# A change to a kernel

A Trainium2 kernel in Tile. Each change is traced through the code before it is run; then its result is given, and at the end why.

## The inputs

From the reference program:

~~~python
D_MODEL = 1024
BATCH = 1
SEQ = 256
DEPTH = 1
MIX_WIDTH = D_MODEL
MOBA_WIDTH = MIX_WIDTH // 2
MOBA_HEAD_DIM = 64
MOBA_HEADS = MOBA_WIDTH // MOBA_HEAD_DIM
MOBA_BLOCK = 256
MOBA_TOPK = 3
QUERY_CHUNK = 128
GDN_WIDTH = MIX_WIDTH - MOBA_WIDTH
GDN_HEAD_DIM = 128
GDN_HEADS = GDN_WIDTH // GDN_HEAD_DIM
GDN_CONV = 4
GDN_CHUNK = 64
IN_SPLITS = (MOBA_WIDTH,) * 4 + (GDN_WIDTH,) * 4 + (GDN_HEADS, GDN_HEADS)
IN_WIDTH = sum(IN_SPLITS)
RMS_EPS = 1e-6
NEG_INF = -1e30
kernel_name = "hymba_moba_gated_deltanet_sandwich"
_drawn_inputs = setup_inputs
def setup_inputs(seed: int = 0) -> dict:
    key = jax.random.key(seed)
    ks = jax.random.split(key, 9)
    f32 = jnp.float32
    x = jax.random.normal(ks[0], (BATCH, SEQ, D_MODEL), f32)
    norm_pre_w = 1.0 + 0.05 * jax.random.normal(ks[1], (DEPTH, D_MODEL), f32)
    w_in = jax.random.normal(ks[2], (DEPTH, D_MODEL, IN_WIDTH), f32) * D_MODEL ** -0.5
    conv_w = jax.random.normal(ks[3], (DEPTH, GDN_CONV, 3 * GDN_WIDTH), f32) * GDN_CONV ** -0.5
    a_log = jnp.log(jax.random.uniform(ks[4], (DEPTH, GDN_HEADS), f32, minval=1.0, maxval=16.0))
    dt = jnp.exp(jax.random.uniform(ks[5], (DEPTH, GDN_HEADS), f32,
                                    minval=math.log(1e-3), maxval=math.log(1e-1)))
    dt_bias = dt + jnp.log(-jnp.expm1(-dt))
    gdn_norm_w = 1.0 + 0.05 * jax.random.normal(ks[6], (DEPTH, GDN_HEAD_DIM), f32)
    w_out = jax.random.normal(ks[7], (DEPTH, MIX_WIDTH, D_MODEL), f32) * MIX_WIDTH ** -0.5
    norm_post_w = 1.0 + 0.05 * jax.random.normal(ks[8], (DEPTH, D_MODEL), f32)
    return {"x": x, "norm_pre_w": norm_pre_w, "w_in": w_in, "conv_w": conv_w,
            "a_log": a_log, "dt_bias": dt_bias, "gdn_norm_w": gdn_norm_w,
            "w_out": w_out, "norm_post_w": norm_post_w}
def setup_inputs(seed=0):
    import zlib
    import numpy as np
    out = dict(_drawn_inputs(seed))
    spreads = {}
    factors = {}
    for name, (base, spread) in spreads.items():
        noise = np.random.default_rng([zlib.crc32(name.encode()), seed]).standard_normal(out[name].shape)
        drawn = base * np.exp(spread * noise) if base else spread * noise
        out[name] = __import__('jax').numpy.asarray(drawn.astype(out[name].dtype))
    for name, factor in factors.items():
        out[name] = (out[name] * factor).astype(out[name].dtype)
    return out
~~~

## The kernel

This version passes the check below. Parts that the changes do not touch are left out, as marked.

~~~python
from contextlib import ExitStack
import concourse.bass as bass
import concourse.tile as tile
from concourse import mybir
from concourse._compat import with_exitstack
F32 = mybir.dt.float32
F32R = mybir.dt.float32r
BF16 = mybir.dt.bfloat16
I32 = mybir.dt.int32
AF = mybir.ActivationFunctionType
OP = mybir.AluOpType
AX = mybir.AxisListType
P = 128
T = 256
NT = T // P
D = 1024
KT = D // P
HA = 8
DA = 64
HG = 4
DG = 128
PIECE = 256
EPS = 1e-6
NEG = -1e30
BASE = 16
NB = P // BASE
RAW_BUFS = 4
HL_BUFS = 5
BANKS = 8
class Buf:
    def __init__(self, pool, tag, shape, dtype, name, prev):
        self.pool, self.tag, self.shape, self.dtype, self.name = pool, tag, list(shape), dtype, name
        self.prev, self.ap, self.touched, self.left, self.closed = prev, None, [], 0, False
    def view(self):
        return View(self, [(0, n) for n in self.shape], list(range(len(self.shape))), ())
class View:
    def __init__(self, buf, box, dims, steps):
        self.buf, self.box, self.dims, self.steps = buf, box, dims, steps
    def __getitem__(self, idx):
        idx = idx if isinstance(idx, tuple) else (idx,)
        box, dims = self.box, self.dims
        if dims is not None:
            if any(i is None for i in idx):
                dims = None
            else:
                box, dims = list(box), []
                for n, d in enumerate(self.dims):
                    lo, hi = box[d]
                    i = idx[n] if n < len(idx) else slice(None)
                    if isinstance(i, slice):
                        a, b, _ = i.indices(hi - lo)
                        box[d] = (lo + a, lo + b)
                        dims.append(d)
                    else:
                        box[d] = (lo + i, lo + i + 1)
        return View(self.buf, box, dims, self.steps + (lambda ap: ap[idx],))
    def rearrange(self, pattern, **kw):
        return View(self.buf, self.box, None, self.steps + (lambda ap: ap.rearrange(pattern, **kw),))
    def to_broadcast(self, shape):
        return View(self.buf, self.box, None, self.steps + (lambda ap: ap.to_broadcast(shape),))
    def bitcast(self, dtype):
        return View(self.buf, self.box, None, self.steps + (lambda ap: ap.bitcast(dtype),))
    def sized(self, n):
        v = View(self.buf, self.box, None, self.steps)
        v.n = n
        return v
    def size(self):
        n = getattr(self, "n", 1)
        if n > 1:
            return n
        for lo, hi in self.box[1:]:
            n *= hi - lo
        return n
    def resolve(self):
        ap = self.buf.ap
        for s in self.steps:
            ap = s(ap)
        return ap
def _overlap(a, b):
    return all(x[0] < y[1] and y[0] < x[1] for x, y in zip(a, b))
class Op:
    __slots__ = ("n", "eng", "call", "args", "kw", "cost", "table", "preds", "succs", "bufs", "start", "end", "pin", "late", "boost")
class Queue:
    def __init__(self, plan, eng, real):
        self._plan, self._eng, self._real = plan, eng, real
    def __getattr__(self, name):
        return lambda *a, **k: self._plan.record(self._eng, self._real, name, a, k)
class Plan:
    LAT = {
        "pe": {"pe": 0, "dve": 200, "act": 200, "pool": 250, "dma": 1250},
        "dve": {"pe": 165, "dve": 127, "act": 200, "pool": 160, "dma": 1250},
        "act": {"pe": 220, "dve": 145, "act": 150, "pool": 170, "dma": 1250},
        "pool": {"pe": 110, "dve": 70, "act": 110, "pool": 102, "dma": 1250},
        "dma": {"pe": 1200, "dve": 1000, "act": 1000, "pool": 1000, "dma": 0},
    }
    TABLE = {AF.Exp: "exp", AF.Silu: "silu", AF.Sqrt: "sqrt"}
    def __init__(self):
        self.ops, self.slots, self.counts, self.boost = [], {}, {}, 0
    def tile(self, pool, shape, dtype, name, tag=None, bufs=1):
        tag = tag or name
        n = self.counts.get(tag, 0)
        self.counts[tag] = n + 1
        slot = f"{tag}_{n % bufs}"
        buf = Buf(pool, slot, shape, dtype, name, self.slots.get(slot))
        self.slots[slot] = buf
        return buf.view()
    def bank(self, shape, name):
        return Buf(None, None, shape, F32, name, None).view()
    def record(self, eng, real, name, args, kw):
        op = Op()
        op.n, op.eng, op.args, op.kw = len(self.ops), eng, args, kw
        op.call = getattr(real, name)
        views = [a for a in list(args) + list(kw.values()) if isinstance(a, View)]
        outs = [a for a in (args[0] if args else None, kw.get("out"), kw.get("accum_out")) if isinstance(a, View)]
        op.pin, op.late, cost = kw.pop("pin", False), kw.pop("late", False), kw.pop("cost", None)
        op.boost = self.boost
        op.table = None
        if eng == "act":
            op.table = self.TABLE.get(args[2] if len(args) > 2 else None)
        if len(args) > 3 and args[3] == OP.pow:
            kw["pow"] = True
        op.cost = cost or self.cost(eng, name, views, kw)
        kw.pop("pow", None)
        op.preds, op.succs, op.bufs = {}, [], []
        whole = name == "matmul" and not (kw["start"] and kw["stop"])
        for v in views:
            w = any(v is o for o in outs)
            b = v.buf
            at = [(0, n) for n in b.shape] if w and whole else v.box
            assert not b.closed, b.name
            if w and b.prev is not None:
                for o, _, _ in b.prev.touched:
                    op.preds[o] = True
                b.prev.closed = True
            for o, box, ow in b.touched:
                if o is not op and (w or ow) and _overlap(box, at):
                    op.preds[o] = True
            b.touched.append((op, at, w))
            if b not in op.bufs:
                op.bufs.append(b)
        self.ops.append(op)
    @staticmethod
    def cost(eng, name, views, kw):
        if not views:
            return 1300
        n = max(v.size() for v in views if v.dims is not None or v is views[0] or hasattr(v, "n"))
        psum = any(v.buf.tag is None for v in views[1:])
        if eng == "pe":
            n = views[0].size()
            if name == "transpose":
                return max(25, 2.5 + n / 1.2)
            m, dt = views[1].size(), views[1].buf.dtype
            c = max(25 if dt == BF16 else 0.79 * m, 2.5 + n / 2.4)
            return 2 * c if dt == F32 else c
        if eng == "dve":
            if name == "tensor_reduce":
                n = max(v.size() for v in views)
            ap = 60 * (name == "tensor_scalar" and len(views) > 2 or name == "scalar_tensor_tensor" and n > 64)
            if name in ("tensor_copy", "tensor_scalar") and not psum:
                return 66 + ap + 0.53 * n
            return 66 + ap + 1.05 * n + (7 * n if name == "reciprocal" else 0)
        if eng == "act":
            return (51 if psum else 94) + 0.833 * n + 94 * sum(isinstance(kw.get(k), View) for k in ("scale", "bias", "accum_out"))
        if eng == "pool":
            if name == "tensor_tensor":
                return 300 + 165 * n if kw.get("pow") else 148 + (1.67 if len(views[0].buf.shape) == 4 else 2.1) * n
            return 30 + 0.85 * n if name == "memset" else 175 + 3.5 * n if n < 16 else 150 + 1.0 * n
        v = views[0]
        return max(60, (v.box[0][1] - v.box[0][0]) * v.size() * 4 / 360)
    def run(self, rank, banks, reverse=False):
        ops = self.ops
        left = {}
        for op in ops:
            left[op] = len(op.succs if reverse else op.preds)
            op.start = op.end = None
        for op in ops:
            for b in op.bufs:
                b.left = len({o for o, _, _ in b.touched})
                b.held = 0.0
        ready = {e: [] for e in ("pe", "dve", "act", "pool", "dma")}
        free = dict.fromkeys(ready, 700.0)
        free["dma"], free["pe"] = 1750.0, 1140.0
        at = {}
        def release(op):
            t = 0.0
            for p in op.succs if reverse else op.preds:
                a, b = (op, p) if reverse else (p, op)
                t = max(t, p.end + self.LAT[a.eng][b.eng])
            at[op] = t
            ready[op.eng].append(op)
        for op in ops:
            if not left[op]:
                release(op)
        bank_free = [0.0] * BANKS
        table = None
        for _ in range(len(ops)):
            best = None
            for e, todo in ready.items():
                cand = []
                for op in todo:
                    t = max(at[op], free[e])
                    if e != "pe":
                        t = max([t] + [b.held for b in op.bufs if b.tag is None])
                    need = [b for b in op.bufs if b.tag is None and b.ap is None] if banks else ()
                    if need:
                        if not bank_free:
                            continue
                        t = max(t, min(bank_free))
                    cand.append((t, op))
                if not cand:
                    continue
                t0 = min(c[0] for c in cand)
                t, op = min(
                    (c for c in cand if c[0] <= t0 + 1),
                    key=lambda c: (-1e9 if c[1].pin else 1e9 if c[1].late else rank[c[1]] - c[1].boost + (5000 if e == "act" and c[1].table not in (None, table) else 0), c[1].n),
                )
                if best is None or t < best[0]:
                    best = (t, op)
            t, op = best
            if banks:
                for b in op.bufs:
                    if b.tag is None and b.ap is None:
                        f = min(bank_free)
                        bank_free.remove(f)
                        b.ap = True
            op.start = t
            c = op.cost
            if op.eng == "pe" and t < COLD and not reverse:
                c *= 2
            if op.eng == "act" and op.table not in (None, table):
                table = op.table
                c += 1300
            op.end = t + c
            free[op.eng] = op.end
            ready[op.eng].remove(op)
            if op.eng != "pe":
                for b in op.bufs:
                    if b.tag is None:
                        b.held = op.end + 30
            if banks:
                for b in op.bufs:
                    b.left -= 1
                    if b.tag is None and not b.left:
                        bank_free.append(max(o.end for o, _, _ in b.touched) + 100)
            for s in op.preds if reverse else op.succs:
                left[s] -= 1
                if not left[s]:
                    release(s)
        for op in ops:
            for b in op.bufs:
                b.ap = None
        return max(op.end for op in ops)
    def order(self):
        for op in self.ops:
            for p in op.preds:
                p.succs.append(op)
        rank = {op: op.n for op in self.ops}
        best = None
        for _ in range(ROUNDS):
            span = self.run(rank, True)
            if best is None or span < best[0]:
                best = (span, {op: (not op.pin, op.start, op.n) for op in self.ops})
            back = self.run({op: -op.end for op in self.ops}, False, reverse=True)
            rank = {op: back - op.end for op in self.ops}
        self.span, self.best = best
        return sorted(self.ops, key=best[1].get)
    def emit(self, psum):
        todo = self.order()
        for op in self.ops:
            for b in op.bufs:
                b.left = len({o for o, _, _ in b.touched})
        open_banks = list(range(BANKS))
        for op in todo:
            for b in op.bufs:
                if b.ap is None:
                    if b.tag is None:
                        b.closed = open_banks.pop(0)
                        full = psum.tile([P, 512], F32, tag=f"bank{b.closed}", name=b.name)
                        n = 1
                        for s in b.shape[1:]:
                            n *= s
                        ap = full[:, :n]
                        if len(b.shape) == 3:
                            ap = ap.rearrange("p (a b) -> p a b", a=b.shape[1])
                        b.ap = ap
                    else:
                        b.ap = b.pool.tile(b.shape, b.dtype, tag=b.tag, name=b.name)
            args = [a.resolve() if isinstance(a, View) else a for a in op.args]
            kw = {k: a.resolve() if isinstance(a, View) else a for k, a in op.kw.items()}
            op.call(*args, **kw)
            for b in op.bufs:
                b.left -= 1
                if b.tag is None and not b.left:
                    open_banks.append(b.closed)
ROUNDS = 4
XSQ = -4000
WARM = 22
COLD = 6900
@with_exitstack
def tile_hybrid(
    ctx: ExitStack,
    tc: tile.TileContext,
    x: bass.AP,
    norm_pre_w: bass.AP,
    w_in: bass.AP,
    conv_w: bass.AP,
    a_log: bass.AP,
    dt_bias: bass.AP,
    gdn_norm_w: bass.AP,
    w_out: bass.AP,
    norm_post_w: bass.AP,
    out: bass.AP,
):
    nc = tc.nc
    ctx.enter_context(tc.manual_schedule())
    sb = ctx.enter_context(tc.tile_pool(name="sb", bufs=1))
    psum = ctx.enter_context(tc.tile_pool(name="ps", bufs=1, space=bass.MemoryType.PSUM))
    plan = Plan()
    V, A, PE, G = (Queue(plan, e, r) for e, r in
                   (("dve", nc.vector), ("act", nc.scalar), ("pe", nc.tensor), ("pool", nc.gpsimd)))
    SP, AQ = Queue(plan, "dma", nc.sync), Queue(plan, "dma", nc.scalar)
    def const(shape, name, dtype=F32):
        return plan.tile(sb, shape, dtype, name)
    def tmp(tag, shape, name, dtype=F32, bufs=2):
        return plan.tile(sb, shape, dtype, name, tag=tag, bufs=bufs)
    def sl(tag, shape, name, dtype=F32):
        return plan.tile(sb, shape, dtype, name, tag=tag)
    bank = plan.bank
    w_cols = w_in[0].rearrange("(kt p) n -> p kt n", p=P)
    A.preload_act_table_set("exp_and_others", pin=True)
    svp = const([KT, P], "svp")
    sv = const([49, P], "sv")
# ... lines 333 to 335 left out
    av_raw = plan.tile(sb, [P, KT, PIECE], F32, "raw_av0", tag="raw", bufs=RAW_BUFS)
    for half in range(2):
        for t in range(NT):
            cs = slice(half * D // 2, (half + 1) * D // 2)
            SP.dma_start(xs[t][:, cs], x[0, t * P : (t + 1) * P, cs], pin=True)
        if half == 0:
            SP.dma_start(svp, norm_pre_w[0].rearrange("(c p) -> c p", p=P), pin=True)
        for k in range(0, KT // 4 if half == 0 else KT, 2):
            if half == 0 or k:
                SP.dma_start(av_raw[:, k : k + 2, :], w_cols[:, k : k + 2, 1024 : 1024 + PIECE], pin=True)
    SP.dma_start(sv[0:48, :], conv_w[0].rearrange("j (c p) -> (j c) p", p=P), pin=True)
    SP.dma_start(sv[48:49, :], gdn_norm_w, pin=True)
    SP.dma_start(alog, a_log[0].partition_broadcast(P), pin=True)
    SP.dma_start(dtb, dt_bias[0].partition_broadcast(P), pin=True)
    def load_piece(c0, name, parts=1):
        raw = plan.tile(sb, [P, KT, PIECE], F32, name, tag="raw", bufs=RAW_BUFS)
        n = KT // parts
        for i in range(parts):
            SP.dma_start(raw[:, i * n : (i + 1) * n, :], w_cols[:, i * n : (i + 1) * n, c0 : c0 + PIECE])
        return raw
    wz = const([P, 512], "wz", BF16)
    V.memset(wz, 0.0, pin=True)
    pz = bank([P, 512], "ps_warm")
    for i in range(WARM):
        PE.matmul(pz[:, :256], wz[:, :P], wz[:, :256], start=True, stop=True, late=True)
    ident = const([P, P], "ident")
    G.memset(ident, 1.0)
    G.affine_select(out=ident, in_=ident, pattern=[[1, P]], compare_op=OP.is_equal,
                    fill=0.0, base=0, channel_multiplier=-1)
    identb = const([P, P], "identb", BF16)
    V.tensor_copy(identb, ident)
    ones = const([P, P], "ones")
    G.memset(ones, 1.0)
    onesr = const([P, P], "onesr", F32R)
    V.tensor_copy(onesr, ones)
    triu = const([P, P], "triu")
    G.affine_select(out=triu, in_=ones, pattern=[[1, P]], compare_op=OP.is_ge,
                    fill=0.0, base=0, channel_multiplier=-1)
    cmask = const([P, P], "cmask", BF16)
    G.memset(cmask, 0.0)
    G.affine_select(out=cmask, in_=cmask, pattern=[[1, P]], compare_op=OP.is_ge,
                    fill=NEG, base=0, channel_multiplier=-1)
    blk = const([P, NB, BASE], "blk")
    G.memset(blk, 1.0)
    G.affine_select(out=blk, in_=blk, pattern=[[-BASE, NB], [0, BASE]], compare_op=OP.is_ge,
                    fill=0.0, base=0, channel_multiplier=1)
    G.affine_select(out=blk, in_=blk, pattern=[[BASE, NB], [0, BASE]], compare_op=OP.is_ge,
                    fill=0.0, base=BASE - 1, channel_multiplier=-1)
    blkr = const([P, P], "blkr", F32R)
    V.tensor_copy(blkr, blk.rearrange("p b c -> p (b c)"))
    blks = const([P, NB, BASE], "blks")
    G.affine_select(out=blks, in_=blk, pattern=[[BASE, NB], [1, BASE]], compare_op=OP.is_gt,
                    fill=0.0, base=0, channel_multiplier=-1)
    emod = const([P, BASE], "emod")
    V.tensor_reduce(emod, ident.rearrange("p (b k) -> p k b", k=BASE), op=OP.add, axis=AX.X)
    nl = P // (2 * BASE)
    lvl = const([P, nl, 2, BASE], "lvl")
    G.memset(lvl[:, :, 0, :], 0.0)
    G.memset(lvl[:, :, 1, :], 1.0)
    G.affine_select(out=lvl[:, :, 1, :], in_=lvl[:, :, 1, :], pattern=[[-2 * BASE, nl], [0, BASE]],
                    compare_op=OP.is_ge, fill=0.0, base=0, channel_multiplier=1)
    G.affine_select(out=lvl[:, :, 1, :], in_=lvl[:, :, 1, :], pattern=[[2 * BASE, nl], [0, BASE]],
                    compare_op=OP.is_ge, fill=0.0, base=BASE - 1, channel_multiplier=-1)
    bias0 = const([P, P + T], "bias0")
    G.iota(bias0[:, :P], pattern=[[1, P]], base=0, channel_multiplier=-1,
           allow_small_or_imprecise_dtypes=True)
    G.affine_select(out=bias0[:, :P], in_=bias0[:, :P], pattern=[[-1, P]], compare_op=OP.is_ge,
                    fill=NEG, base=0, channel_multiplier=1)
    G.iota(bias0[:, P:], pattern=[[1, T]], base=-P, channel_multiplier=-1,
           allow_small_or_imprecise_dtypes=True)
    G.affine_select(out=bias0[:, P:], in_=bias0[:, P:], pattern=[[-1, T]], compare_op=OP.is_ge,
                    fill=NEG, base=P, channel_multiplier=1)
    slopes = [2.0 ** -(h + 1) for h in range(HA)]
    qscale = const([P, HA // 2], "qscale")
# ... lines 410 to 416 left out
    def raise_to(y, x, e, shape):
        n = 1
        for d in shape[1:]:
            n *= d
        ev = power[e][:, :n]
        if len(shape) == 3:
            ev = ev.rearrange("p (a b) -> p a b", a=shape[1])
        G.tensor_tensor(y, x, ev, OP.pow)
    def columns(rows, n, name):
        ps = bank([P, n], f"ps_{name}")
        PE.transpose(ps, rows, ident[:n, :n])
        c = const([P, n], name)
        V.tensor_copy(c, ps)
        return c
# ... lines 431 to 443 left out
    plan.boost = XSQ
# ... lines 445 to 450 left out
    plan.boost = 0
# ... lines 452 to 462 left out
    rb2 = rb[:, None, :].to_broadcast([P, 2, T])
    def split_into(raw_ap, hi_ap, lo_ap, eng=V):
        A.activation(hi_ap, raw_ap, AF.Copy)
        eng.tensor_tensor(lo_ap, raw_ap, hi_ap, OP.subtract)
    def hl_tiles(shape, name):
        return [plan.tile(sb, shape, F32R, f"{name}_{p}", tag=p, bufs=HL_BUFS) for p in ("hi", "lo")]
    def proj_piece(c0, name):
        raw = load_piece(c0, f"raw_{name}")
        ps = bank([P, 2, T], f"ps_{name}")
        for c in range(2):
            hi, lo = hl_tiles([P, KT, P], f"{name}{c}")
            split_into(raw[:, :, c * P : (c + 1) * P], hi, lo)
            for k in range(KT):
                PE.matmul(ps[:, c, :], hi[:, k, :], hhi[:, k, :], start=(k == 0), stop=False)
                PE.matmul(ps[:, c, :], hi[:, k, :], hlo[:, k, :], start=False, stop=False)
                PE.matmul(ps[:, c, :], lo[:, k, :], hhi[:, k, :], start=False, stop=(k == KT - 1))
        return ps
    va = const([P, NT, HA * DA], "va")
    ba = const([P, NT, 2 * HG], "ba")
    for hh in range(2):
        n = PIECE + 2 * HG * hh
        raw = av_raw
        if hh:
            raw = plan.tile(sb, [P, KT, n], F32, f"raw_av{hh}", tag="raw", bufs=RAW_BUFS)
# ... lines 487 to 490 left out
        banks = [bank([P, n], f"ps_av{hh}_{t}") for t in range(NT)]
# ... lines 492 to 508 left out
    plan.boost = 30000
    GS = [P, NT, HG]
    def gt(name):
        return const(GS, name)
    bet = gt("bet")
    A.activation(bet, ba[:, :, :HG], AF.Exp, scale=-1.0)
    V.tensor_scalar(bet, bet, 1.0, None, op0=OP.add)
    V.reciprocal(bet, bet)
    ea = const([P, HG], "ea")
    A.activation(ea, alog, AF.Exp)
    xa = gt("xa")
    V.tensor_tensor(xa, ba[:, :, HG:], dtb[:, None, :].to_broadcast(GS), OP.add)
    ab = gt("ab")
    A.activation(ab, xa, AF.Abs)
    A.activation(ab, ab, AF.Exp, scale=-1.0)
    s2 = gt("s2")
    V.tensor_scalar(s2, ab, 2.0, None, op0=OP.add)
    V.reciprocal(s2, s2)
    V.tensor_tensor(s2, s2, ab, OP.mult)
# ... lines 528 to 531 left out
    for n in (15, 13, 11, 9, 7, 5, 3):
        V.scalar_tensor_tensor(acc, acc, 2.0 / n, z2, op0=OP.add, op1=OP.mult)
    V.scalar_tensor_tensor(acc, acc, 2.0, s2, op0=OP.add, op1=OP.mult)
    V.scalar_tensor_tensor(acc, xa, 0.0, acc, op0=OP.max, op1=OP.add)
    gneg = gt("gneg")
    V.tensor_tensor(gneg, acc, ea[:, None, :].to_broadcast(GS), OP.mult)
    gg = [const(GS, f"gg{i}", F32R) for i in range(2)]
    V.tensor_scalar(gg[0], gneg, -1.0, None, op0=OP.mult)
    V.scalar_tensor_tensor(gg[1], gneg, -1.0, gg[0], op0=OP.mult, op1=OP.subtract)
    HB = [P, HG, P]
    ngc = gt("ngc")
    egc = gt("egc")
    dT = []
    for t in range(NT):
        pc = bank([P, HG], f"ps_gc{t}")
        PE.matmul(pc, triu, gneg[:, t, :], start=True, stop=True)
        V.tensor_copy(ngc[:, t, :], pc)
        A.activation(egc[:, t, :], ngc[:, t, :], AF.Exp, scale=-1.0)
        pr = bank(HB, f"ps_gr{t}")
        d = sl(f"dT{t}", HB, f"dT{t}")
        PE.matmul(pr, identb, cmask[:, None, :].to_broadcast(HB), start=True, stop=False)
        for i in range(2):
            gu = sl(f"gu{i}", HB, f"gu{t}{i}", F32R)
            G.tensor_tensor(gu, triu[:, None, :].to_broadcast(HB), gg[i][:, t, :, None].to_broadcast(HB), OP.mult, cost=1003)
            PE.matmul(pr, onesr, gu, start=False, stop=(i == 1))
        for h in range(HG):
            A.activation(d[:, h, :], pr[:, h, :], AF.Exp, bias=ngc[:, t, h : h + 1])
        dT.append(d)
    plan.boost = 0
    def conv_proj(group, dst, name):
        for half in range(2):
            ps = proj_piece(2048 + group * 512 + half * PIECE, f"{name}{half}")
            xr = tmp("convx", [P, 2, T], f"x_{name}{half}")
            V.tensor_tensor(xr, ps, rb2, OP.mult)
            y = tmp("convy", [P, 2, T], f"y_{name}{half}")
            for c in range(2):
                ct = group * 4 + half * 2 + c
                A.activation(y[:, c, :], xr[:, c, :], AF.Copy, scale=cols[:, 36 + ct : 37 + ct])
                for j in (2, 1, 0):
                    sft = 3 - j
                    V.scalar_tensor_tensor(y[:, c, sft:], xr[:, c, : T - sft],
                                           cols[:, j * 12 + ct : j * 12 + ct + 1], y[:, c, sft:],
                                           op0=OP.mult, op1=OP.add)
            A.activation(dst[:, half * 2 : half * 2 + 2, :], y, AF.Silu)
    def token_major(src, t, name):
        ps = bank(HB, f"ps_{name}{t}")
        for h in range(HG):
            PE.transpose(ps[:, h, :], src[:, h, t * P : (t + 1) * P], ident)
        return ps
    def sumsq(src, name):
        m = gt(f"m_{name}")
        pss = []
        for t in range(NT):
            ps = token_major(src, t, f"t{name}")
            pss.append(ps)
            for h in range(HG):
                jk = tmp("sqj", [P, P], f"sq_{name}{t}{h}")
                A.activation(jk, ps[:, h, :], AF.Square, accum_out=m[:, t, h : h + 1])
        V.tensor_scalar(m, m, EPS, None, op0=OP.add)
        return m, pss
    kT = sl("s0", [P, HG, T], "kT")
# ... lines 593 to 602 left out
    for t in range(NT):
        ts = slice(t * P, (t + 1) * P)
        pk = bank(HB, f"ps_kk{t}")
        b = sl(f"bT{t}", HB, f"bT{t}")
        for h in range(HG):
            PE.matmul(pk[:, h, :], kT[:, h, ts], kT[:, h, ts], start=True, stop=True)
        for h in range(HG):
            V.scalar_tensor_tensor(b[:, h, :], pk[:, h, :], dd[:, t, h : h + 1], dT[t][:, h, :],
                                   op0=OP.mult, op1=OP.mult)
        bT.append(b)
    kdec = sl("kdec", HB, "kdec")
    V.tensor_tensor(kdec, ktok[0], dT[0][:, :, P - 1 : P].to_broadcast(HB), OP.mult)
    NH = NT * HG
    CB = [P, HG, NB, BASE]
    cmp_ = const([P, NH, BASE], "cmp")
    ghi = const([P, NH, BASE], "ghi", F32R)
    glo = const([P, NH, BASE], "glo", F32R)
    wc = const([P, NH, BASE], "wc")
    gb = []
    for t in range(NT):
        hs = slice(t * HG, (t + 1) * HG)
        eb = emod[:, None, :].to_broadcast([P, HG, BASE])
        ms = sl(f"ms{t}", CB, f"msk{t}")
        G.tensor_tensor(ms, bT[t].rearrange("p h (b c) -> p h b c", b=NB), blks[:, None].to_broadcast(CB), OP.mult, cost=1225)
        V.tensor_reduce(cmp_[:, hs, :], ms.rearrange("p h b c -> p h c b"), op=OP.add, axis=AX.X)
        V.scalar_tensor_tensor(cmp_[:, hs, :], cmp_[:, hs, :], -1.0, eb, op0=OP.mult, op1=OP.add)
        V.tensor_copy(ghi[:, hs, :], cmp_[:, hs, :])
        V.tensor_tensor(glo[:, hs, :], cmp_[:, hs, :], ghi[:, hs, :], OP.subtract)
        g_ = sl(f"gb{t}", [P, HG, BASE, BASE], f"gb{t}")
        RS = [P, HG, BASE, BASE]
        parts = []
        for tag, part in (("s3", ghi), ("s4", glo)):
            r = sl(tag, RS, f"gR{tag}{t}", F32R)
            G.tensor_tensor(r, part[:, hs, None, :].to_broadcast(RS), emod[:, None, :, None].to_broadcast(RS), OP.mult)
            parts.append(r)
        for u in range(2):
            us = slice(2 * u, 2 * u + 2)
            pg = bank([P, 512], f"ps_gb{t}{u}")
            for i, r in enumerate(parts):
                PE.matmul(pg, blkr, r[:, us, :, :].rearrange("p h k c -> p (h k c)"), start=(i == 0), stop=(i == 1))
            A.activation(g_[:, us, :, :].rearrange("p h k c -> p (h k c)"), pg, AF.Copy)
        gb.append(g_)
        V.tensor_copy(wc[:, hs, :], eb)
    for c in range(1, BASE):
        for t in range(NT):
            hs = slice(t * HG, (t + 1) * HG)
            pr_ = tmp(f"wprod{t}", [P, HG, BASE], f"wprod{c}_{t}")
            V.tensor_tensor(pr_[:, :, : c + 1], wc[:, hs, : c + 1], gb[t][:, :, : c + 1, c], OP.mult)
            V.tensor_reduce(wc[:, hs, c : c + 1], pr_[:, :, : c + 1], op=OP.add, axis=AX.X)
    wT, xX = [], []
    for t in range(NT):
        w = sl(f"wT{t}", HB, f"wT{t}")
        V.tensor_tensor(w.rearrange("p h (b c) -> p h b c", b=NB),
                        wc[:, t * HG : (t + 1) * HG, None, :].to_broadcast(CB),
                        blk[:, None].to_broadcast(CB), OP.mult)
        xt = sl(f"xX{t}", HB, f"xX{t}")
        V.transpose(xt.rearrange("p h c -> p (h c)"), w.rearrange("p h c -> p (h c)"))
        wT.append(w)
        xX.append(xt)
    n = P // (2 * BASE)
    def half_cols(m, i, h=None):
        if h is None:
            return m.rearrange("p h (n two s) -> p h n two s", n=n, two=2)[:, :, :, i, :]
        return m[:, h, :].rearrange("p (n two s) -> p n two s", n=n, two=2)[:, :, i, :]
    for t in range(NT):
        ns = sl(f"ms{t}", HB, f"ns{t}")
        G.tensor_tensor(ns, bT[t], lvl.rearrange("p n two s -> p (n two s)")[:, None, :].to_broadcast(HB), OP.mult)
        yz = sl(f"yz{t}", HB, f"yz{t}")
        G.memset(yz, 0.0)
        py = bank([P, HG, 64], f"ps_y16_{t}")
        for h in range(HG):
            PE.matmul(py[:, h, :], ns[:, h, :], half_cols(xX[t], 0, h), start=True, stop=True)
        A.activation(half_cols(yz, 0).sized(256), py.rearrange("p h (n s) -> p h n s", n=n), AF.Copy)
        pw = bank([P, HG, 64], f"ps_w16_{t}")
        for h in range(HG):
# ... lines 678 to 681 left out
        for m, i, p_ in ((wT[t], 1, pw), (xX[t], 0, px)):
            hc = half_cols(m, i).sized(256)
            V.tensor_tensor(hc, hc, p_.rearrange("p h (n s) -> p h n s", n=n), OP.subtract)
    L = 2 * BASE
    for t in range(NT):
        py = bank([P, HG, L], f"ps_y32_{t}")
        pw = bank([P, HG, L], f"ps_w32_{t}")
        px = bank([P, HG, L], f"ps_x32_{t}")
        yz = sl(f"yz{t}", [P, HG, L], f"yz32_{t}")
        halves = [(slice(b, b + L), slice(b + L, b + 2 * L)) for b in range(0, P, 2 * L)]
        for r1, r2 in halves:
            for h in range(HG):
# ... lines 694 to 703 left out
    H = P // 2
    for t in range(NT):
        py = bank([P, HG, H], f"ps_y64_{t}")
# ... lines 707 to 715 left out
    mq, _ = sumsq(qT, "q")
# ... lines 717 to 735 left out
    S = None
    for t in range(NT):
# ... lines 738 to 757 left out
        if t == 0:
# ... lines 759 to 761 left out
            S = sl("S", HB, "S")
# ... lines 763 to 780 left out
        G.tensor_scalar(m, m, EPS, None, op0=OP.add)
# ... lines 782 to 791 left out
    QT = ((0, slice(0, P)), (1, slice(P, P + T)))
# ... lines 793 to 834 left out
    def mix_split(mm, hi, lo, half):
        hs = slice(2 * half, 2 * half + 2)
        A.activation(hi[:, hs, :], mm, AF.Copy)
        V.tensor_tensor(lo[:, hs, :], mm, hi[:, hs, :], OP.subtract)
    def z_piece(c0, name):
        ps = proj_piece(c0, name)
        z = tmp("convx", [P, 2, T], f"x_{name}")
        V.tensor_tensor(z, ps, rb2, OP.mult)
        A.activation(z, z, AF.Silu)
        return z
# ... lines 845 to 865 left out
    for part, (k0, hi_m, lo_m) in enumerate(((4, dhi, dlo), (0, ahi, alo))):
        pieces = []
        for n in range(2):
            raw = plan.tile(sb, [P, 4, 512], F32, f"raw_o{part}{n}", tag="raw", bufs=RAW_BUFS)
# ... lines 870 to 906 left out
_INS = ["x", "norm_pre_w", "w_in", "conv_w", "a_log", "dt_bias", "gdn_norm_w", "w_out", "norm_post_w"]
_OUTS = [((1, 256, 1024), "float32")]
def kernel(**inputs):
# ... lines 910 to 915 left out
    arrays, args = {}, []
    for name in _INS:
        a = _np.ascontiguousarray(inputs[name])
        arrays[f"in_{name}_dram"] = a
        args.append(nc.dram_tensor(f"in_{name}_dram", a.shape, _mybir.dt.from_np(a.dtype), kind="ExternalInput").ap())
    for i, (shape, dtype) in enumerate(_OUTS):
        dt = _mybir.dt.from_np(_np.dtype(dtype))
        args.append(nc.dram_tensor(f"out_{i}_dram", shape, dt, kind="ExternalOutput").ap())
# ... lines 924 to 928 left out
~~~

## The check

Each version is built for the chip and then run in the instruction-level simulator with its race detector on. The run must end, and the outputs must be finite and agree with the reference within bounds. A version can fail by a data race, a semaphore race, a deadlock, NaN or inf, wrong values, a read of memory that it has not written, or a refusal by the build. The simulator fills memory that was never written with NaN and refuses most reads of bytes that still belong to an earlier tile. Tile gives a tile its slot at its first write; tiles of one tag take their slots in the order in which the code first writes them, while other ready work may be reordered; a deadlock over slots is found when the kernel is built.

## Change 1, to the kernel above

~~~diff
--- before.py
+++ after.py
@@ -1,3 +1,4 @@
+import math
 from contextlib import ExitStack
 import concourse.bass as bass
 import concourse.tile as tile
@@ -79,7 +80,7 @@
 def _overlap(a, b):
     return all(x[0] < y[1] and y[0] < x[1] for x, y in zip(a, b))
 class Op:
-    __slots__ = ("n", "eng", "call", "args", "kw", "cost", "table", "preds", "succs", "bufs", "start", "end", "pin", "late", "boost")
+    __slots__ = ("n", "eng", "call", "args", "kw", "cost", "table", "preds", "succs", "bufs", "start", "end", "pin", "late", "boost", "work")
 class Queue:
     def __init__(self, plan, eng, real):
         self._plan, self._eng, self._real = plan, eng, real
@@ -121,6 +122,10 @@
             kw["pow"] = True
         op.cost = cost or self.cost(eng, name, views, kw)
         kw.pop("pow", None)
+        op.work = 0.0
+        if eng == "pe":
+            k, m = views[1].box[0][1] - views[1].box[0][0], P if name == "transpose" else views[1].size()
+            op.work = max(k, m) / P * views[0].size() / (1.2 if views[1].buf.dtype == F32 else 2.4)
         op.preds, op.succs, op.bufs = {}, [], []
         whole = name == "matmul" and not (kw["start"] and kw["stop"])
         for v in views:
@@ -191,8 +196,8 @@
         for op in ops:
             if not left[op]:
                 release(op)
-        bank_free = [0.0] * BANKS
-        table = None
+        bank_free = [(0.0, i) for i in range(BANKS)]
+        table, load = None, 1.0
         for _ in range(len(ops)):
             best = None
             for e, todo in ready.items():
@@ -205,28 +210,33 @@
                     if need:
                         if not bank_free:
                             continue
-                        t = max(t, min(bank_free))
+                        t = max(t, min(bank_free)[0])
                     cand.append((t, op))
                 if not cand:
                     continue
                 t0 = min(c[0] for c in cand)
                 t, op = min(
                     (c for c in cand if c[0] <= t0 + 1),
-                    key=lambda c: (-1e9 if c[1].pin else 1e9 if c[1].late else rank[c[1]] - c[1].boost + (5000 if e == "act" and c[1].table not in (None, table) else 0), c[1].n),
+                    key=lambda c: (-1e9 if c[1].pin else 1e9 if c[1].late else rank[c[1]] - c[1].boost
+                    + (TABLE if e == "act" and c[1].table not in (None, table) else 0)
+                    + (SPARSE if load < LOAD and e == "pe" and c[1].work < 0.75 * c[1].cost else 0), c[1].n),
                 )
-                if best is None or t < best[0]:
-                    best = (t, op)
-            t, op = best
+                if best is None or (t, rank[op]) < best[0]:
+                    best = ((t, rank[op]), op, t)
+            _, op, t = best
             if banks:
                 for b in op.bufs:
                     if b.tag is None and b.ap is None:
                         f = min(bank_free)
                         bank_free.remove(f)
-                        b.ap = True
+                        b.ap, b.closed = True, f[1]
             op.start = t
             c = op.cost
             if op.eng == "pe" and t < COLD and not reverse:
                 c *= 2
+            if op.eng == "pe":
+                f = math.exp(-(t + c - free["pe"]) / WINDOW)
+                load = load * f + (1 - f) * op.work / (t + c - free["pe"])
             if op.eng == "act" and op.table not in (None, table):
                 table = op.table
                 c += 1300
@@ -241,7 +251,7 @@
                 for b in op.bufs:
                     b.left -= 1
                     if b.tag is None and not b.left:
-                        bank_free.append(max(o.end for o, _, _ in b.touched) + 100)
+                        bank_free.append((max(o.end for o, _, _ in b.touched) + 200, b.closed))
             for s in op.preds if reverse else op.succs:
                 left[s] -= 1
                 if not left[s]:
@@ -259,23 +269,19 @@
         for _ in range(ROUNDS):
             span = self.run(rank, True)
             if best is None or span < best[0]:
-                best = (span, {op: (not op.pin, op.start, op.n) for op in self.ops})
+                best = (span, {op: (not op.pin, op.start, op.n) for op in self.ops},
+                        {b: b.closed for op in self.ops for b in op.bufs if b.tag is None})
             back = self.run({op: -op.end for op in self.ops}, False, reverse=True)
             rank = {op: back - op.end for op in self.ops}
-        self.span, self.best = best
+        self.span, self.best, self.banks = best
         return sorted(self.ops, key=best[1].get)
     def emit(self, psum):
         todo = self.order()
-        for op in self.ops:
-            for b in op.bufs:
-                b.left = len({o for o, _, _ in b.touched})
-        open_banks = list(range(BANKS))
         for op in todo:
             for b in op.bufs:
                 if b.ap is None:
                     if b.tag is None:
-                        b.closed = open_banks.pop(0)
-                        full = psum.tile([P, 512], F32, tag=f"bank{b.closed}", name=b.name)
+                        full = psum.tile([P, 512], F32, tag=f"bank{self.banks[b]}", name=b.name)
                         n = 1
                         for s in b.shape[1:]:
                             n *= s
@@ -288,13 +294,13 @@
             args = [a.resolve() if isinstance(a, View) else a for a in op.args]
             kw = {k: a.resolve() if isinstance(a, View) else a for k, a in op.kw.items()}
             op.call(*args, **kw)
-            for b in op.bufs:
-                b.left -= 1
-                if b.tag is None and not b.left:
-                    open_banks.append(b.closed)
 ROUNDS = 4
+TABLE = 5000
+WINDOW = 1500.0
+LOAD = 0.6
+SPARSE = 100000
 XSQ = -4000
-WARM = 22
+WARM = 28
 COLD = 6900
 @with_exitstack
 def tile_hybrid(
@@ -362,8 +368,6 @@
     G.memset(ident, 1.0)
     G.affine_select(out=ident, in_=ident, pattern=[[1, P]], compare_op=OP.is_equal,
                     fill=0.0, base=0, channel_multiplier=-1)
-    identb = const([P, P], "identb", BF16)
-    V.tensor_copy(identb, ident)
     ones = const([P, P], "ones")
     G.memset(ones, 1.0)
     onesr = const([P, P], "onesr", F32R)
@@ -371,10 +375,6 @@
     triu = const([P, P], "triu")
     G.affine_select(out=triu, in_=ones, pattern=[[1, P]], compare_op=OP.is_ge,
                     fill=0.0, base=0, channel_multiplier=-1)
-    cmask = const([P, P], "cmask", BF16)
-    G.memset(cmask, 0.0)
-    G.affine_select(out=cmask, in_=cmask, pattern=[[1, P]], compare_op=OP.is_ge,
-                    fill=NEG, base=0, channel_multiplier=-1)
     blk = const([P, NB, BASE], "blk")
     G.memset(blk, 1.0)
     G.affine_select(out=blk, in_=blk, pattern=[[-BASE, NB], [0, BASE]], compare_op=OP.is_ge,
@@ -549,13 +549,14 @@
         A.activation(egc[:, t, :], ngc[:, t, :], AF.Exp, scale=-1.0)
         pr = bank(HB, f"ps_gr{t}")
         d = sl(f"dT{t}", HB, f"dT{t}")
-        PE.matmul(pr, identb, cmask[:, None, :].to_broadcast(HB), start=True, stop=False)
         for i in range(2):
             gu = sl(f"gu{i}", HB, f"gu{t}{i}", F32R)
             G.tensor_tensor(gu, triu[:, None, :].to_broadcast(HB), gg[i][:, t, :, None].to_broadcast(HB), OP.mult, cost=1003)
-            PE.matmul(pr, onesr, gu, start=False, stop=(i == 1))
+            PE.matmul(pr, onesr, gu, start=(i == 0), stop=(i == 1))
         for h in range(HG):
             A.activation(d[:, h, :], pr[:, h, :], AF.Exp, bias=ngc[:, t, h : h + 1])
+        G.affine_select(out=d, in_=d, pattern=[[0, HG], [1, P]], compare_op=OP.is_ge,
+                        fill=0.0, base=0, channel_multiplier=-1)
         dT.append(d)
     plan.boost = 0
     def conv_proj(group, dst, name):
~~~

### Trace

1. The diff, hunk by hunk.
   - `import math`, and a slot `"work"` on `Op`.
   - `record` sets `op.work` from the boxes of `views[1]` and `views[0]` for PE operations.
   - `run`: `bank_free` holds (time, index) pairs, `load` is tracked, the choice key gains `TABLE` and `SPARSE`, ties go by `rank`, and `b.closed` holds a bank index. The release margin goes from 100 to 200.
   - `order` keeps a third item, a buffer-to-bank map. `emit` reads `self.banks[b]`, and its own bank list goes.
   - Constants: `TABLE`, `WINDOW`, `LOAD`, `SPARSE`, and `WARM` 28.
   - `identb` and `cmask` (BF16 SBUF tiles) and their writers go.
   - The mask matmul into `pr` goes, the first `onesr` matmul takes `start`, and a GpSimd `affine_select` on `d` (`dT0`, `dT1`, [128, 4, 128]) is added.

2. Names. Every `PE.matmul` printed passes views as its first three arguments, so `views[1]` is the stationary operand; in `PE.transpose` it is the source. For `PE.matmul(pc, triu, gneg[:, t, :], ...)`: k = 128, m = 128, output size 4, `work` = 4/1.2. The slot is declared, so the assignment works. Inside `run` the bare `TABLE` is the module constant 5000; the class dictionary is reached only as `self.TABLE`. The two do not clash.

3. Load. `f = math.exp(-(t + c - free["pe"]) / WINDOW)` and the division use the old `free["pe"]`, because `free[op.eng] = op.end` comes later. PE candidates have `t >= free[e]` and c is at least a few ns, so the denominator is positive. First trip: free is 1140; a 256-column BF16 warm matmul costs about 109, doubled to 218. No division by zero arises.

4. Bank bookkeeping. Start: (0.0, 0) to (0.0, 7). The first allocation takes (0.0, 0): `b.ap = True`, `b.closed = 0`. After its last operation, (end + 200, 0) returns. A later user has `t = max(t, min(bank_free)[0])`, hence starts after that end, and removes the same minimum. With eight allocations outstanding the list is empty and `continue` skips the candidate, so no ninth index exists.

5. Can the emitted order contradict the map? `emit` sorts by `(not op.pin, op.start, op.n)`. Within one bank index the next tile's first operation starts at least 200 after the old tile's last end, hence sorts later. The printed pinned operations are DMAs, the table preload and `wz`'s memset, none of which touches a bank. The snapshot is taken before the reverse run, and that run has `banks` false and writes no `closed`. The record-time test `assert not b.closed` runs before any scheduling. Map and order belong to the same round, so a bank tile is never asked for while a predecessor has accesses still to be emitted.

6. Could `best` stay `None`? That needs all eight banks held by tiles whose next operations need another bank. The new penalty can alter which tiles open. The printed groups hold few at once: two `ps_av`, two in `sumsq`, three in the doubling levels. A warm bank is not blocking, since the late matmuls are ready whenever PE has nothing else. Many of the groups lie in left-out lines, so the worst case cannot be counted here; nothing printed shows a cycle.

7. `WARM` 28: `pz[:, :256]` is written six more times, each with `start=True`. The same 1 KiB of one bank is rewritten and no printed line reads it. Harmless.

8. Removed names. The printed uses of `identb` and `cmask` are the removed matmul alone. A use in left-out lines would be a `NameError`; none is visible.

9. The group into `pr`. Before: the mask with `start`, then i = 0 and i = 1. Now i = 0 has `start=True, stop=False`, and i = 1 has `start=False, stop=True`. Each writes 4·128 = 512 fp32, exactly one bank. The Trainium skill's PSUM page says the first flagged matmul clears the bits of the bank and overwrites, and the next adds. Both cover all 128 partitions and 512 columns, so no stale value remains. `whole` makes both write the full box, so the recorder orders them.

10. Does the new select keep the right triangle? The value is c − p, kept where ≥ 0. The old matmul gave `cmask[p, c]` through an identity: 0 for c ≥ p, NEG elsewhere, so exp gave 0. Now p = 0 keeps all columns; p = 64 keeps 64 to 127; p = 127 keeps 127 only. Pattern `[[0, HG], [1, P]]` repeats this for all four heads. The orientation matches, and the diagonal is kept in both.

11. Operands and ordering of the select. `d` is fp32 SBUF from `sl`, not PSUM, so GpSimd may access it. `out` and `in_` are one view, as for `ident`. `record` takes `kw.get("out")`, so it counts as a write: its box overlaps the four `A.activation(d[:, h, :], ...)` writes, giving four predecessors. Later readers, `dT[t][:, h, :]` in `bT` and `dT[0][:, :, P - 1 : P]` in `kdec`, overlap it and depend on it. Tile supplies the semaphores across ACT, Pool and DVE. On Pool the neighbours are the `gu` multiplies, which touch other tiles. Each partition is read and written in its own row, so no core needs another's data.

12. What reaches exp in the discarded triangle? `ngc[p]` is the cumulative sum of positive `gneg`; `pr[c]` is its negative at c. For c < p the exponent is the sum of `gneg` over c+1..p, now positive. `gneg` is softplus(xa)·exp(a_log), with exp(a_log) in 1 to 16 and dt in 0.001 to 0.1. A middling head, dt 0.01 and factor 8, gives roughly 0.13 a token, about 17 over 127 tokens: finite. A head with dt 0.1 and factor 16 gives over 2 a token, hence over 250, and fp32 exp overflows above 88. So an inf in `d` is possible, depending on the drawn heads.

13. Does such an inf spread? The select is a choice with `fill=0.0`, not a product, so the cell becomes 0. Every printed reader of `d` follows the select by step 11. No accumulator output is attached to those exps. Inf lives only in `d` between two instructions. A run that objects to any transient inf would stop there; the stated check asks for finite outputs. This remains the one open exposure.

14. Weighing. Scheduling and bank mapping close by steps 4 and 5, PSUM accumulation by step 9, mask values by step 10, ordering by step 11. The riskiest new access is the in-place select over possibly infinite cells; the line that closes it is `compare_op=OP.is_ge, fill=0.0`, which replaces them before any use. Were it to fail, a non-finite exp on the way would be met first, with a bank shortage in the planner as a remote second. The forecast is a pass.

Verdict before the run: it passes the check (chance of passing: 70 in 100).

### Result

The version produced NaN or inf.

~~~text
NonfiniteError: dt.float32@ps_gr0_580_set+384:[[512, 128], [1, 128]]_acted has 80 nonfinite elements, 0.48828125%
~~~

## Trying a fix

Step 12 found it: `ps_gr0`, offset 384, is head 3's block at t=0, and 80 of its 16384 exponentials overflow. The select comes too late. The exponent needs a ceiling before Exp; 60 leaves kept cells, at or near zero and below, untouched, for all heads and both t.

~~~diff
--- before.py
+++ after.py
@@ -555,5 +555,6 @@
             PE.matmul(pr, onesr, gu, start=(i == 0), stop=(i == 1))
         for h in range(HG):
-            A.activation(d[:, h, :], pr[:, h, :], AF.Exp, bias=ngc[:, t, h : h + 1])
+            V.tensor_scalar(d[:, h, :], pr[:, h, :], ngc[:, t, h : h + 1], 60.0, op0=OP.add, op1=OP.min)
+        A.activation(d, d, AF.Exp)
         G.affine_select(out=d, in_=d, pattern=[[0, HG], [1, P]], compare_op=OP.is_ge,
                         fill=0.0, base=0, channel_multiplier=-1)
~~~

Every exponent is now at most 60, so Exp stays finite near 1e26 and the select still zeroes the discarded triangle. Kept exponents receive the same fp32 sum as the bias gave. Eight Vector operations are added and eight activations become two, with no new tile. The remaining risks are the new order of the plan changing bank occupancy, and a later fault that the early stop hid. A pass is likely. Chance of passing: 80 in 100.

The patched version passed the check.

The run confirms that nothing non-finite is left and that the outputs agree with the reference; the patched version was not run on a chip. The patch cures the fault: it bounds the exponent itself before Exp. It keeps the removal of the mask matmul and gives up the bias fused into the activation, adding Vector work and a wait of Exp on Vector.

## Why change 1 failed

The simulator rejects a non-finite result of an intermediate activation, not only of an output; the failing run shows this. Before the change, `PE.matmul(pr, identb, cmask[:, None, :].to_broadcast(HB), start=True, stop=False)` put NEG into the discarded cells ahead of Exp, so none of them could overflow.

The failing version was not run on a chip. If the select truly replaces the cells there, the inf vanishes and the clamp changes no value that a later line reads; this stays open.

The trace in hindsight. Step 13 went wrong. Step 12 had already derived the overflow ("over 250, and fp32 exp overflows above 88"), but step 13 set it aside because "the stated check asks for finite outputs", and step 14 forecast a pass. Step 13 named a run that objects to a transient inf as the open exposure, yet the check lists "NaN or inf" among the failures without limiting it to outputs.

The printed code sufficed: the inputs draw exp(a_log) from 1 to 16 and dt up to 0.1, and the exp sits before the select with no clamp on its argument. Step 10 holds for the final mask values; what matters is that the old mask acted before the exp and the new one after it.

The bank shortage of step 6 did not appear: the failing version was planned and built, and stopped in the simulator at the exp. The patched version, planned anew, passed.

To carry over. When a mask moves from before an exp to after it, work out from the drawn input ranges whether the exponent of a discarded cell can overflow, and where it can, bound it or fill it with a large negative value before the exp. This simulator rejects an overflow in the intermediate result even if a later select overwrites it.
